# A change to a kernel

A Trainium2 kernel in Tile. Each change is traced through the code before it is run; then its result is given, and at the end why.

## The inputs

From the reference program:

~~~python
D_MODEL = 1024
BATCH = 1
SEQ = 256
DEPTH = 1
N_HEADS = 8
HEAD_DIM = D_MODEL // N_HEADS
ATTN_WIDTH = N_HEADS * HEAD_DIM
MOBA_BLOCK = 256
MOBA_TOPK = 3
Q_CHUNK = 32
ROPE_THETA = 10000.0
SSM_WIDTH = D_MODEL // 2
SSM_GROUP = 16
SSM_GROUPS = SSM_WIDTH // SSM_GROUP
SSM_STATE = 64
DT_MIN = 1e-3
DT_MAX = 1e-1
N_BRANCHES = 2
D_FF = 4 * D_MODEL
RMS_EPS = 1e-6
NEG_BIG = -1e30
IN_WIDTH = 3 * ATTN_WIDTH + SSM_WIDTH + N_BRANCHES * D_MODEL
kernel_name = "hybrid_moba_s5_gated_block"
_drawn_inputs = setup_inputs
def setup_inputs(seed: int = 0) -> dict:
    key = jax.random.key(seed)
    ks = jax.random.split(key, 20)
    f32 = jnp.float32
    nrm = lambda k, s, sc: jax.random.normal(k, s, f32) * sc
    x = jax.random.normal(ks[0], (BATCH, SEQ, D_MODEL), f32)
    norm_mix_g = 1.0 + nrm(ks[1], (DEPTH, D_MODEL), 0.02)
    w_in = nrm(ks[2], (DEPTH, D_MODEL, IN_WIDTH), D_MODEL ** -0.5)
    n_idx = jnp.arange(SSM_STATE, dtype=f32)
    lam_re = -0.5 + nrm(ks[3], (DEPTH, SSM_GROUPS, SSM_STATE), 0.01)
    lam_im = jnp.broadcast_to(math.pi * n_idx, (DEPTH, SSM_GROUPS, SSM_STATE)) \
        + nrm(ks[4], (DEPTH, SSM_GROUPS, SSM_STATE), 0.01)
    log_step = jax.random.uniform(ks[5], (DEPTH, SSM_GROUPS), f32,
                                  math.log(DT_MIN), math.log(DT_MAX))
    b_sc = (2.0 * SSM_GROUP) ** -0.5
    b_re = nrm(ks[6], (DEPTH, SSM_GROUPS, SSM_STATE, SSM_GROUP), b_sc)
    b_im = nrm(ks[7], (DEPTH, SSM_GROUPS, SSM_STATE, SSM_GROUP), b_sc)
    c_sc = (2.0 * SSM_STATE) ** -0.5
    c_re = nrm(ks[8], (DEPTH, SSM_GROUPS, SSM_GROUP, SSM_STATE), c_sc)
    c_im = nrm(ks[9], (DEPTH, SSM_GROUPS, SSM_GROUP, SSM_STATE), c_sc)
    d_skip = nrm(ks[10], (DEPTH, SSM_GROUPS, SSM_GROUP), 1.0)
    w_glu = nrm(ks[11], (DEPTH, SSM_WIDTH, 2 * D_MODEL), SSM_WIDTH ** -0.5)
    w_out = nrm(ks[12], (DEPTH, D_MODEL, D_MODEL), D_MODEL ** -0.5)
    norm_mlp_g = 1.0 + nrm(ks[13], (DEPTH, D_MODEL), 0.02)
    w_up = nrm(ks[14], (DEPTH, D_MODEL, D_FF), D_MODEL ** -0.5)
    w_down = nrm(ks[15], (DEPTH, D_FF, D_MODEL), D_FF ** -0.5)
    norm_final_g = 1.0 + nrm(ks[16], (D_MODEL,), 0.02)
    return {"x": x, "norm_mix_g": norm_mix_g, "w_in": w_in, "lam_re": lam_re,
            "lam_im": lam_im, "log_step": log_step, "b_re": b_re, "b_im": b_im,
            "c_re": c_re, "c_im": c_im, "d_skip": d_skip, "w_glu": w_glu,
            "w_out": w_out, "norm_mlp_g": norm_mlp_g, "w_up": w_up,
            "w_down": w_down, "norm_final_g": norm_final_g}
def setup_inputs(seed=0):
    import zlib
    import numpy as np
    out = dict(_drawn_inputs(seed))
    spreads = {}
    factors = {'norm_mix_g': 8.0,
     'lam_re': 64.0,
     'lam_im': 35.4,
     'log_step': 36.744,
     'b_re': 50.784,
     'b_im': 49.912,
     'c_re': 49.104,
     'c_im': 49.824,
     'norm_mlp_g': 3.09,
     'norm_final_g': 8.179}
    for name, (base, spread) in spreads.items():
        noise = np.random.default_rng([zlib.crc32(name.encode()), seed]).standard_normal(out[name].shape)
        drawn = base * np.exp(spread * noise) if base else spread * noise
        out[name] = __import__('jax').numpy.asarray(drawn.astype(out[name].dtype))
    for name, factor in factors.items():
        out[name] = (out[name] * factor).astype(out[name].dtype)
    return out
~~~

## The kernel

This version passes the check below.

~~~python
import math
from contextlib import ExitStack
import numpy as np
import concourse.bass as bass
from concourse import mybir
F32 = mybir.dt.float32
F32R = mybir.dt.float32r
BF16 = mybir.dt.bfloat16
I32 = mybir.dt.int32
AF = mybir.ActivationFunctionType
ALU = mybir.AluOpType
PSUM = bass.MemoryType.PSUM
P = 128
D = 1024
T = 256
KD = D // P
HEADS = 8
SSM = 512
ST = 16
FF = 4096
EPS = 1e-6
MAGIC = 12582912.0
LOG2E = 1.4426950408889634
LN2_HI = 0.693359375
LN2_LO = -2.12194440e-4
INV_2PI = 1.0 / (2.0 * math.pi)
TWO_PI_1 = 6.28125
TWO_PI_2 = float(np.float32(np.floor((2.0 * math.pi - TWO_PI_1) * 2.0 ** 20) / 2.0 ** 20))
TWO_PI_3 = float(np.float32(2.0 * math.pi - TWO_PI_1 - TWO_PI_2))
TURN = 2.0 * math.pi
RAW, HI, LO = 5, 4, 4
SPLIT_PRIO = 450
HEAT = 12
LAST = 4
QK = 2
ORDER = "V0 V1 P0 T0 T1 T2 T3 X0 K0 S0 G0 K1 Q0 A0 S1 G1 K2 Q1 A1 S2 G2 K3 Q2 A2 S3 G3 Q3 A3 B0 B1 B2 B3 X1"
def build(ctx, tc, dr, out):
    nc = tc.nc
    V, S, G, PE = nc.vector, nc.scalar, nc.gpsimd, nc.tensor
    keep = ctx.enter_context(tc.tile_pool(name="keep", bufs=1))
    ps = ctx.enter_context(tc.tile_pool(name="ps", bufs=1, space=PSUM))
    ph1 = tc.tile_pool(name="ph1", bufs=1)
    p1 = ph1.__enter__()
    def bank(tag, bufs, name):
        return ps.tile([P, 2, T], F32, tag=tag, bufs=bufs, name=name)
    def mm_bank(name):
        return bank("mm", 3, name)
    def att_bank(name):
        return bank("att", 2, name)
    def w_load(src, name):
        raw = keep.tile([P, 1024], F32, tag="raw", bufs=RAW, name=f"raw_{name}")
        nc.sync.dma_start(raw, src)
        return raw
    def w_unit(src, name, raw=None):
        if raw is None:
            raw = w_load(src, name)
        hi = keep.tile([P, 1024], F32R, tag="hi", bufs=HI, name=f"hi_{name}")
        lo = keep.tile([P, 1024], F32R, tag="lo", bufs=LO, name=f"lo_{name}")
        with tc.high_priority(SPLIT_PRIO):
            split(hi, lo, raw)
        return hi, lo
    def split(hi, lo, x):
        S.copy(hi, x)
        V.tensor_sub(lo, x, hi.bitcast(F32))
    def mm3(o, wh, wl, xh, xl, first, last, **kw):
        PE.matmul(o, wh, xh, start=first, stop=False, **kw)
        PE.matmul(o, wh, xl, start=False, stop=False, **kw)
        PE.matmul(o, wl, xh, start=False, stop=last, **kw)
    acts, loads = [], []
    def behind(ins, others):
        for o in others:
            tc.add_manual_dep(ins, o.name, mybir.DependencyInfo(
                mybir.DependencyClass.NoSync, mybir.DependencyReason.DATA), reason="table set")
    def use_set(func):
        load = S.preload_act_table(func).ins
        behind(load, acts + loads)
        acts.clear()
        loads[:] = [load]
    def act(*args, **kw):
        ins = S.activation(*args, **kw).ins
        behind(ins, loads)
        acts.append(ins)
    use_set(AF.Sin)
    par = keep.tile([P, 68], F32, name="par")
    nc.sync.dma_start(par, dr["par"])
    g_mix, g_mlp, dsk = par[:, 0:8], par[:, 8:16], par[:, 16:20]
    lre, lim, lst = par[:, 20:36], par[:, 36:52], par[:, 52:68]
    xT = p1.tile([P, KD, T], F32, tag="v", name="xT")
    u_raw = []
    for c in range(4):
        raw = keep.tile([P, 1024], F32, tag="raw", bufs=RAW, name=f"raw_u{c}")
        if c:
            nc.sync.dma_start(xT[:, 2 * c : 2 * c + 2, :], dr["xT"][:, 2 * c : 2 * c + 2, :])
        for k2 in range(2):
            if c == 0:
                nc.sync.dma_start(xT[:, k2, :], dr["xT"][:, k2, :])
            nc.sync.dma_start(raw[:, k2 * 512 : (k2 + 1) * 512],
                              dr["w_u"][c, :, k2 * 512 : (k2 + 1) * 512])
        u_raw.append(raw)
    early = {0: w_load(dr["w_in"][0], "v00")}
    cst = keep.tile([P, 896], F32, name="cst")
    nc.sync.dma_start(cst, dr["cst"])
    cos_c, sin_c, tpos = cst[:, 0:256], cst[:, 256:512], cst[:, 512:640]
    ident, tri = cst[:, 640:768], cst[:, 768:896]
    ones = keep.tile([P, 1], F32, name="ones")
    V.memset(ones, 1.0)
    half_pi = keep.tile([P, 1], F32, name="half_pi")
    V.memset(half_pi, math.pi / 2)
    quarter = keep.tile([P, 1], F32, name="quarter")
    V.memset(quarter, 0.25)
    heat = p1.tile([P, 512], BF16, tag="sw", name="heat")
    V.memset(heat, 0.0)
    hot = att_bank("hot").rearrange("p a b -> p (a b)")
    for i in range(HEAT):
        PE.matmul(hot, heat[:, 0:P], heat, start=True, stop=True)
    xgh = keep.tile([P, KD, T], F32R, tag="xh", name="xgh")
    xgl = keep.tile([P, KD, T], F32R, tag="xl", name="xgl")
    sq = p1.tile([P, KD, T], F32, tag="yhl", name="sq")
    u_acc = [bank("x", 2, f"u{c}") for c in range(2)]
    for c in range(4):
        wh = keep.tile([P, 1024], F32R, tag="hi", bufs=HI, name=f"hi_u{c}")
        wl = keep.tile([P, 1024], F32R, tag="lo", bufs=LO, name=f"lo_u{c}")
        for k2 in range(2):
            k, cols = 2 * c + k2, slice(k2 * 512, (k2 + 1) * 512)
            S.activation(xgh[:, k, :], xT[:, k, :], AF.Copy, scale=g_mix[:, k : k + 1])
            V.scalar_tensor_tensor(xgl[:, k, :], xT[:, k, :], g_mix[:, k : k + 1],
                                   xgh[:, k, :].bitcast(F32), op0=ALU.mult, op1=ALU.subtract)
            split(wh[:, cols], wl[:, cols], u_raw[c][:, cols])
            for m in range(4):
                w = slice(k2 * 512 + m * P, k2 * 512 + (m + 1) * P)
                mm3(u_acc[m // 2][:, m % 2, :], wh[:, w], wl[:, w], xgh[:, k, :], xgl[:, k, :],
                    k == 0 and m % 2 == 0, k == KD - 1, skip_group_check=True)
    for c in range(4):
        S.activation(sq[:, 2 * c : 2 * c + 2, :], xT[:, 2 * c : 2 * c + 2, :], AF.Square)
        if c:
            V.tensor_add(sq[:, 0:2, :], sq[:, 0:2, :], sq[:, 2 * c : 2 * c + 2, :])
    def rsqrt(eng, dst, m, tmp):
        V.tensor_scalar(tmp.bitcast(I32), m.bitcast(I32), 1, None, op0=ALU.logical_shift_right)
        V.tensor_scalar(dst.bitcast(I32), tmp.bitcast(I32), -1.0, 1597463007.0,
                        op0=ALU.mult, op1=ALU.add)
        eng.tensor_scalar(m, m, -0.5, None, op0=ALU.mult)
        for _ in range(3):
            eng.tensor_mul(tmp, dst, dst)
            eng.tensor_mul(tmp, tmp, m)
            eng.tensor_scalar(tmp, tmp, 1.5, None, op0=ALU.add)
            eng.tensor_mul(dst, tmp, dst)
    ms = att_bank("ms")
    for h in range(2):
        for i in range(2):
            PE.matmul(ms[:, 0, h : h + 1], sq[:, i, h * P : (h + 1) * P], ones,
                      start=(i == 0), stop=(i == 1))
    rsm = p1.tile([P, 6], F32, name="rsm")
    V.tensor_scalar(rsm[:, 0:2], ms[:, 0, 0:2], 1.0 / D, EPS, op0=ALU.mult, op1=ALU.add)
    rs_tok = rsm[:, 2:4]
    rsqrt(G, rs_tok, rsm[:, 0:2], rsm[:, 4:6])
    rs_ps = att_bank("rs_ps")
    for h in range(2):
        PE.matmul(rs_ps[:, 0, h * P : (h + 1) * P], rs_tok[:, h : h + 1].to_broadcast([P, P]),
                  ident, start=True, stop=True)
    rs = p1.tile([P, T], F32, name="rs")
    S.copy(rs, rs_ps[:, 0, :])
    rs_bc = rs.unsqueeze(1).to_broadcast([P, 2, T])
    rcos = p1.tile([P, T], F32, name="rcos")
    rsin = p1.tile([P, T], F32, name="rsin")
    u = p1.tile([P, 4, 2, P], F32, name="u")
    U2 = p1.tile([P, 8, P + 2], F32, name="U2")
    G.memset(U2, 0.0)
    def by_parity(ap):
        return ap.rearrange("p a (j e) -> p a e j", e=2)
    rs_par = rs.rearrange("p (j e) -> p e j", e=2).unsqueeze(1).to_broadcast([P, 2, 2, P])
    for c in range(2):
        V.tensor_mul(u[:, 2 * c : 2 * c + 2], by_parity(u_acc[c]), rs_par)
    V.tensor_mul(rcos, cos_c, rs)
    V.tensor_mul(rsin, sin_c, rs)
    for q in range(4):
        for e in range(2):
            r = 64 * (q % 2) + 32 * e
            dst = U2[r : r + 32, :, e : e + P].rearrange("p (m h) j -> p m h j", h=2)
            nc.scalar.dma_start(dst[:, :, q // 2, :], u[32 * q : 32 * (q + 1), :, e, :])
    def in_unit(i, name):
        return w_unit(dr["w_in"][i], f"{name}_{i}", early.get(i))
    def proj_pair(first, name):
        acc = mm_bank(name)
        for j in range(2):
            wh, wl = in_unit(first + j, name)
            for k in range(KD):
                mm3(acc[:, j, :], wh[:, k * P : (k + 1) * P], wl[:, k * P : (k + 1) * P],
                    xgh[:, k, :], xgl[:, k, :], k == 0, k == KD - 1)
        return acc
    ident_b = p1.tile([P, P], BF16, name="ident_b")
    G.tensor_copy(ident_b, ident)
    tri_b = p1.tile([P, P], BF16, name="tri_b")
    G.tensor_copy(tri_b, tri)
    v = p1.tile([P, 2, D], F32, tag="v", name="v")
    rcos_b = rcos.unsqueeze(1).to_broadcast([P, 2, T])
    rsin_b = rsin.unsqueeze(1).to_broadcast([P, 2, T])
    def v_chunk(c):
        acc = [mm_bank(f"v{c}{h}").rearrange("p a b -> p (a b)") for h in range(2)]
        for kk_ in range(4):
            wh, wl = in_unit(4 * c + kk_, "v")
            for k2 in range(2):
                k = 2 * kk_ + k2
                w2h, w2l = wh[:, k2 * 512 : (k2 + 1) * 512], wl[:, k2 * 512 : (k2 + 1) * 512]
                for hf in range(2):
                    xh, xl = xgh[:, k, hf * P : (hf + 1) * P], xgl[:, k, hf * P : (hf + 1) * P]
                    PE.matmul(acc[hf], xh, w2h, start=(k == 0), stop=False)
                    PE.matmul(acc[hf], xh, w2l, start=False, stop=False)
                    PE.matmul(acc[hf], xl, w2h, start=False, stop=(k == KD - 1))
        for hf in range(2):
            S.activation(v[:, hf, c * 512 : (c + 1) * 512], acc[hf], AF.Copy,
                         scale=rs_tok[:, hf : hf + 1])
    def rope(acc, name):
        sw = p1.tile([P, 2, T], F32, tag="sw", name="sw")
        S.copy(sw[0:64], acc[64:128])
        S.copy(sw[64:128], acc[0:64])
        o = p1.tile([P, 2, T], F32, tag=name, bufs=QK, name=name)
        V.tensor_mul(o, acc, rcos_b)
        V.tensor_mul(sw, sw, rsin_b)
        V.tensor_add(o, o, sw)
        return o
    scale = P ** -0.5
    mixA = p1.tile([P, KD, T], F32, name="mixA")
    def attn_head(q, k, j):
        s = att_bank("s").rearrange("p a b -> p (a b)")
        PE.matmul(s[:, 0:128], q[:, j, 0:128], k[:, j, 0:128], start=True, stop=False,
                  skip_group_check=True)
        PE.matmul(s[:, 0:128], ident_b, tri_b, start=False, stop=True, skip_group_check=True)
        PE.matmul(s[:, 128:384], q[:, j, 128:256], k[:, j, :], start=True, stop=False,
                  skip_group_check=True)
        PE.matmul(s[:, 256:384], ident_b, tri_b, start=False, stop=True, skip_group_check=True)
        st = p1.tile([P, 6], F32, tag="st", bufs=2, name="st")
        V.tensor_reduce(st[:, 0:1], s[:, 0:128], axis=mybir.AxisListType.X, op=ALU.max)
        V.tensor_reduce(st[:, 1:2], s[:, 128:384], axis=mybir.AxisListType.X, op=ALU.max)
        V.tensor_scalar(st[:, 0:2], st[:, 0:2], -scale, None, op0=ALU.mult)
        pr = p1.tile([P, 384], F32, tag="pr", bufs=2, name="pr")
        act(pr[:, 0:128], s[:, 0:128], AF.Exp, bias=st[:, 0:1], scale=scale,
                     accum_out=st[:, 2:3])
        act(pr[:, 128:384], s[:, 128:384], AF.Exp, bias=st[:, 1:2], scale=scale,
                     accum_out=st[:, 3:4])
        V.reciprocal(st[:, 4:6], st[:, 2:4])
        S.activation(pr[:, 0:128], pr[:, 0:128], AF.Copy, scale=st[:, 4:5])
        S.activation(pr[:, 128:384], pr[:, 128:384], AF.Copy, scale=st[:, 5:6])
        return pr
    def attn_pt(pr):
        pt = att_bank("pt").rearrange("p a b -> p (a b)")
        for i in range(3):
            PE.transpose(pt[:, i * P : (i + 1) * P], pr[:, i * P : (i + 1) * P], ident)
        pts = p1.tile([P, 384], F32, tag="pts", bufs=2, name="pts")
        S.copy(pts, pt[:, 0:384])
        return pts
    def attn_out(hp, prs, tha):
        pts = [attn_pt(x) for x in prs]
        o = att_bank("o")
        for j in range(2):
            hd = 2 * hp + j
            PE.matmul(o[:, j, :], v[:, 0, hd * P : (hd + 1) * P], pts[j][:, 0:256],
                      start=True, stop=False, skip_group_check=True)
            PE.matmul(o[:, j, 128:256], v[:, 1, hd * P : (hd + 1) * P], pts[j][:, 256:384],
                      start=False, stop=True, skip_group_check=True)
        V.scalar_tensor_tensor(mixA[:, 2 * hp : 2 * hp + 2, :], tha, 1.0, o,
                               op0=ALU.add, op1=ALU.mult)
    def gate(first, dst):
        acc = proj_pair(first, "g")
        V.tensor_mul(dst, acc, rs_bc)
        act(dst, dst, AF.Tanh, scale=0.5)
    def prepare():
        bpad = p1.tile([P, 2, ST, 32], F32, tag="sg2", name="bpad")
        tc.keep_in_program_order(
            nc.sync.dma_start(bpad, dr["bpad"].rearrange("p (c a b) -> p c a b", c=2, b=32)))
        bc = p1.tile([P, 4, ST, 16], F32, tag="craw", name="bc")
        tc.keep_in_program_order(
            nc.sync.dma_start(bc, dr["bc"].rearrange("p (c a b) -> p c a b", c=4, b=16)))
        cnt = [0]
        def t16(dt=F32):
            cnt[0] += 1
            return p1.tile([P, ST], dt, name=f"s{cnt[0]}")
        def ts(x, s1, op0, s2=None, op1=None, o=None):
            o = t16() if o is None else o
            if op1 is None:
                V.tensor_scalar(o, x, s1, None, op0=op0)
            else:
                V.tensor_scalar(o, x, s1, s2, op0=op0, op1=op1)
            return o
        def tt(a, b, op):
            o = t16()
            V.tensor_tensor(o, a, b, op=op)
            return o
        def stt(a, s, b, op0, op1):
            o = t16()
            V.scalar_tensor_tensor(o, a, s, b, op0=op0, op1=op1)
            return o
        def horner(z, coefs, last):
            p = ts(z, coefs[0], ALU.mult)
            for c in coefs[1:]:
                p = stt(p, c, z, ALU.add, ALU.mult)
            return stt(p, 1.0, last, ALU.add, ALU.mult) if last is not None else p
        def exp16(x):
            xc = ts(x, -88.0, ALU.max, 88.7, ALU.min)
            k = ts(ts(xc, LOG2E, ALU.mult, MAGIC, ALU.add), MAGIC, ALU.subtract)
            r = stt(k, -LN2_HI, xc, ALU.mult, ALU.add)
            r = stt(k, -LN2_LO, r, ALU.mult, ALU.add)
            p = horner(r, [1 / 5040, 1 / 720, 1 / 120, 1 / 24, 1 / 6, 0.5, 1.0], None)
            bits = ts(k, 127.0, ALU.add, 8388608.0, ALU.mult, o=t16(I32))
            return stt(p, 1.0, bits.bitcast(F32), ALU.add, ALU.mult)
        step = exp16(lst)
        mag = exp16(tt(lre, step, ALU.mult))
        th = tt(lim, step, ALU.mult)
        kk = ts(ts(th, INV_2PI, ALU.mult, MAGIC, ALU.add), MAGIC, ALU.subtract)
        th = stt(kk, -TWO_PI_1, th, ALU.mult, ALU.add)
        th = stt(kk, -TWO_PI_2, th, ALU.mult, ALU.add)
        th = stt(kk, -TWO_PI_3, th, ALU.mult, ALU.add)
        turn = ts(th, INV_2PI, ALU.mult)
        turn_hi = t16(F32R)
        V.tensor_copy(turn_hi, turn)
        turn_hi = turn_hi.bitcast(F32)
        turn_nlo = tt(turn_hi, turn, ALU.subtract)
        h = ts(th, 0.5, ALU.mult)
        z = tt(h, h, ALU.mult)
        fact = math.factorial
        sh = horner(z, [(-1.0) ** (n // 2) / fact(n) for n in (13, 11, 9, 7, 5, 3)], h)
        ch = ts(horner(z, [(-1.0) ** (n // 2) / fact(n) for n in (12, 10, 8, 6, 4, 2)], None),
                1.0, ALU.add)
        ms2 = tt(mag, sh, ALU.mult)
        mag2 = tt(mag, mag, ALU.mult)
        n_r = stt(tt(ms2, sh, ALU.mult), -2.0, ts(mag, 1.0, ALU.subtract), ALU.mult, ALU.add)
        n_i = stt(ms2, 2.0, ch, ALU.mult, ALU.mult)
        a_r, a_i = ts(n_r, 1.0, ALU.add), n_i
        rden = t16()
        V.reciprocal(rden, tt(tt(lre, lre, ALU.mult), tt(lim, lim, ALU.mult), ALU.add))
        c_r = tt(tt(tt(n_r, lre, ALU.mult), tt(n_i, lim, ALU.mult), ALU.add), rden, ALU.mult)
        c_i = tt(tt(tt(n_i, lre, ALU.mult), tt(n_r, lim, ALU.mult), ALU.subtract), rden, ALU.mult)
        def wide(x):
            return x.unsqueeze(2).to_broadcast([P, ST, 16])
        def compact(name):
            return p1.tile([P, ST, 16], F32, tag=name, name=name)
        def cmul(o_r, o_i, x_r, x_i, y_r, y_i, neg_i):
            w = compact("cw")
            V.tensor_mul(o_r, x_r, wide(y_r))
            V.tensor_mul(w, x_i, wide(y_i))
            (V.tensor_add if neg_i else V.tensor_sub)(o_r, o_r, w)
            V.tensor_mul(o_i, x_i, wide(y_r))
            V.tensor_mul(w, x_r, wide(y_i))
            (V.tensor_sub if neg_i else V.tensor_add)(o_i, o_i, w)
        def place(dst, k, src):
            for g in range(2):
                r = slice(64 * g, 64 * (g + 1))
                G.tensor_scalar(dst[r, :, k + 16 * g : k + 16 * (g + 1)], src[r], 1.0, None,
                                    op0=ALU.mult)
        Bs = [p1.tile([P, ST, 64], F32, tag=f"y{c}", name=f"Bs{c}") for c in range(2)]
        ab = [compact(f"ab{c}") for c in range(2)]
        cmul(ab[0], ab[1], bc[:, 0], bc[:, 1], a_r, a_i, False)
        for c in range(2):
            G.memset(Bs[c], 0.0)
            G.tensor_scalar(Bs[c][:, :, 0:32], bpad[:, c], 1.0, None, op0=ALU.mult)
            place(Bs[c], 32, ab[c])
        W2 = [keep.tile([P, 2, 8, P], F32, tag=f"b4{c}", name=f"W2{c}") for c in range(2)]
        for c in range(2):
            G.memset(W2[c], 0.0)
            bsp = Bs[c].rearrange("p (a b) k -> p a (b k)", b=2)
            for hf in range(2):
                tp = att_bank("bt").rearrange("p a b -> p (a b)")
                for i in range(4):
                    PE.transpose(tp[:, i * P : (i + 1) * P], bsp[:, 4 * hf + i, :], ident)
                tp = tp.rearrange("p (a b) -> p a b", b=P)
                for j in range(2):
                    r = slice(64 * j, 64 * (j + 1))
                    S.copy(W2[c][r, j, 4 * hf : 4 * hf + 4, :], tp[r])
        Wr = p1.tile([P, ST, 64], F32, name="Wr")
        nWi = p1.tile([P, ST, 64], F32, name="nWi")
        G.memset(Wr, 0.0)
        G.memset(nWi, 0.0)
        V.tensor_scalar(bc[:, 3], bc[:, 3], -1.0, None, op0=ALU.mult)
        cc = [compact(f"ab{c}") for c in range(2)]
        cmul(cc[0], cc[1], bc[:, 2], bc[:, 3], c_r, c_i, True)
        place(Wr, 0, cc[0])
        place(nWi, 0, cc[1])
        ca = [p1.tile([P, 384], F32, tag="pr", bufs=2, name=f"ca{c}")[:, 0:256].rearrange(
            "p (a b) -> p a b", b=16) for c in range(2)]
        cmul(ca[0], ca[1], cc[0], cc[1], a_r, a_i, True)
        place(Wr, 32, ca[0])
        place(nWi, 32, ca[1])
        Dt = p1.tile([P, 8, P], F32, tag="craw", name="Dt")
        G.memset(Dt, 0.0)
        dps = att_bank("dps").rearrange("p a b -> p (a b)").rearrange("p (m b) -> p m b", m=4)
        for m in range(4):
            for c, w_ in enumerate((Wr, nWi)):
                PE.matmul(dps[:, m, :], bpad[:, c, 4 * m : 4 * m + 4, :].rearrange("p a b -> p (a b)"),
                          w_[:, 4 * m : 4 * m + 4, 0:32], start=(c == 0), stop=(c == 1))
        for q in range(4):
            r = 64 * (q % 2) + 32
            dst = Dt[r : r + 32, :, r : r + 32].rearrange("p (m h) j -> p m h j", h=2)
            S.copy(dst[:, :, q // 2, :], dps[32 * q : 32 * (q + 1), :, 32 * q : 32 * (q + 1)])
        return W2, Wr, nWi, Dt, mag2, turn_hi, turn_nlo
    ssm = []
    yT = p1.tile([P, 4, 2, P], F32, tag="y0", name="yT")
    ysb = p1.tile([P, 4, 2, P], F32, tag="y1", name="ysb")
    def rot(name, bufs=1):
        return p1.tile([P, 4, P], F32, tag=name, bufs=bufs, name=name)
    def tables(m):
        turn_hi, turn_nlo = ssm[5:]
        uhi, ang = rot("ra"), rot("rb")
        for q in range(4):
            t = 4 * m + q
            S.activation(uhi[:, q, :], tpos, AF.Copy, scale=turn_hi[:, t : t + 1])
        V.tensor_scalar(ang, uhi, -0.1, MAGIC, op0=ALU.add, op1=ALU.add)
        V.scalar_tensor_tensor(ang, ang, MAGIC, uhi, op0=ALU.subtract, op1=ALU.subtract)
        for q in range(4):
            t = 4 * m + q
            V.scalar_tensor_tensor(ang[:, q, :], tpos, turn_nlo[:, t : t + 1], ang[:, q, :],
                                   op0=ALU.mult, op1=ALU.add)
        cs, sn = rot("cs", 4), rot("sn", 4)
        S.activation(cs, ang, AF.Abs)
        S.activation(sn, ang, AF.Abs, bias=quarter)
        act(cs, cs, AF.Sin, scale=-TURN, bias=half_pi)
        act(sn, sn, AF.Sin, scale=-TURN, bias=half_pi)
        return cs, sn
    tabs = {}
    def ssm_quad(m):
        W2, Wr, nWi, Dt, mag2 = ssm[:5]
        cs, sn = tabs.pop(m)
        xr, xi = [bank("x", 2, n).rearrange("p a b -> p (a b)").rearrange("p (q j) -> p q j", q=4)
                  for n in ("xr", "xi")]
        for dst, w_ in ((xr, W2[0]), (xi, W2[1])):
            for q in range(4):
                p = 2 * m + q // 2
                PE.matmul(dst[:, q, :], w_[:, q % 2, p, :], U2[:, p, 0:P], start=True, stop=True)
        a, b, c, d = rot("ra"), rot("rb"), rot("rc"), rot("rd")
        V.tensor_mul(a, xr, cs)
        V.tensor_mul(b, xi, sn)
        V.tensor_add(a, a, b)
        V.tensor_mul(c, xi, cs)
        V.tensor_mul(d, xr, sn)
        V.tensor_sub(c, c, d)
        for q in range(4):
            t = 4 * m + q
            g = mag2[:, t : t + 1].to_broadcast([P, P])
            V.tensor_tensor_scan(b[:, q, :], g, a[:, q, :], 0.0, op0=ALU.mult, op1=ALU.add)
            V.tensor_tensor_scan(d[:, q, :], g, c[:, q, :], 0.0, op0=ALU.mult, op1=ALU.add)
        sr, si, w = rot("sr"), rot("si"), rot("sw_")
        V.tensor_mul(sr, b, cs)
        V.tensor_mul(w, d, sn)
        V.tensor_sub(sr, sr, w)
        V.tensor_mul(si, b, sn)
        V.tensor_mul(w, d, cs)
        V.tensor_add(si, si, w)
        y = bank("y", 1, "y")
        for h in range(2):
            p = 2 * m + h
            PE.matmul(y[:, h, 0:P], Dt[:, p, :], U2[:, p, 1 : P + 1], start=(h == 0), stop=False,
                      skip_group_check=True)
        for i, (w_, s_) in enumerate(((Wr, sr), (nWi, si))):
            for h in range(2):
                for j in range(2):
                    q = 2 * h + j
                    PE.matmul(y[64 * j : 64 * (j + 1), h, 0:P], w_[:, 4 * m + q, :], s_[:, q, :],
                              start=False, stop=(i == 1), skip_group_check=True)
        if m < 3:
            S.copy(ysb[:, m], y[:, :, 0:P])
        for q in range(4):
            for e in range(2):
                r = 64 * (q % 2) + 32 * e
                dst = yT[32 * q : 32 * (q + 1), m, e, :]
                if m < 3:
                    nc.scalar.dma_start(dst, ysb[r : r + 32, m, q // 2, :])
                else:
                    (S.copy if e else V.tensor_copy)(dst, y[r : r + 32, q // 2, 0:P])
        V.scalar_tensor_tensor(yT[:, m], u[:, m], dsk[:, m : m + 1], yT[:, m],
                               op0=ALU.mult, op1=ALU.add)
    thb, qk, prs, tha = [None] * 4, {}, {}, {}
    for step in ORDER.split():
        part, n = step[0], int(step[1])
        if part == "V":
            v_chunk(n)
        elif part == "P":
            ssm.extend(prepare())
        elif part == "T":
            tabs[n] = tables(n)
        elif part == "X":
            use_set((AF.Exp, AF.Gelu_apprx_tanh, AF.Sin)[n])
        elif part == "K":
            qk[n] = (rope(proj_pair(8 + 6 * n, "q"), "q"), rope(proj_pair(10 + 6 * n, "k"), "k"))
        elif part == "S":
            q, k = qk.pop(n)
            prs[n] = [attn_head(q, k, j) for j in range(2)]
        elif part == "G":
            tha[n] = p1.tile([P, 2, T], F32, tag="tha", bufs=2, name="tha")
            gate(12 + 6 * n, tha[n])
        elif part == "A":
            attn_out(n, prs.pop(n), tha.pop(n))
        elif part == "Q":
            ssm_quad(n)
        elif part == "B":
            thb[n] = p1.tile([P, 2, T], F32, tag=("cs", "sn")[n // 2], bufs=4, name=f"thb{n}")
            gate(32 + 2 * n, thb[n])
    yhl = p1.tile([P, KD, T], F32R, tag="yhl", name="yhl")
    yflat = yT.rearrange("p m e j -> p m (e j)")
    for m in range(4):
        act(yflat[:, m, :], yflat[:, m, :], AF.Gelu_apprx_tanh)
        split(yhl[:, m, :], yhl[:, 4 + m, :], yflat[:, m, :])
    mxh = keep.tile([P, KD, T], F32R, tag="b40", name="mxh")
    mxl = keep.tile([P, KD, T], F32R, tag="b41", name="mxl")
    for m in range(KD):
        wh, wl = w_unit(dr["w_glu"][m], f"glu{m}")
        acc = mm_bank(f"glu{m}")
        for j in (1, 0):
            for k in range(4):
                o = (2 * k + j) * P
                mm3(acc[:, j, :], wh[:, o : o + P], wl[:, o : o + P],
                    yhl[:, k, :], yhl[:, 4 + k, :], k == 0, k == 3)
        sg = p1.tile([P, T], F32, tag="sg", bufs=2, name="sg")
        act(sg, acc[:, 1, :], AF.Tanh, scale=0.5)
        V.scalar_tensor_tensor(sg, sg, 1.0, acc[:, 0, :], op0=ALU.add, op1=ALU.mult)
        tb = thb[m // 2][:, m % 2, :]
        V.scalar_tensor_tensor(tb, tb, 1.0,
                               sg.rearrange("p (e j) -> p j e", e=2), op0=ALU.add, op1=ALU.mult)
        V.scalar_tensor_tensor(mixA[:, m, :], tb, 0.5, mixA[:, m, :],
                               op0=ALU.mult, op1=ALU.add)
        split(mxh[:, m, :], mxl[:, m, :], mixA[:, m, :])
    ph1.__exit__(None, None, None)
    p2 = ctx.enter_context(tc.tile_pool(name="ph2", bufs=1))
    xT = p2.tile([P, KD, T], F32, name="xT2")
    nc.sync.dma_start(xT, dr["xT"])
    accs = [mm_bank(f"wo{i}") for i in range(3)] + [bank("y", 1, "wo3")]
    for k in range(KD):
        wh, wl = w_unit(dr["w_out"][k], f"wo{k}")
        for m in range(KD):
            mm3(accs[m // 2][:, m % 2, :], wh[:, m * P : (m + 1) * P], wl[:, m * P : (m + 1) * P],
                mxh[:, k, :], mxl[:, k, :], k == 0 and m % 2 == 0, k == KD - 1,
                skip_group_check=True)
    x2h = keep.tile([P, KD, T], F32R, tag="xh", name="x2h")
    x2l = keep.tile([P, KD, T], F32R, tag="xl", name="x2l")
    for i in range(4):
        xc = xT[:, 2 * i : 2 * i + 2, :]
        V.scalar_tensor_tensor(xc, accs[i], 0.5, xc, op0=ALU.mult, op1=ALU.add)
        for m in (2 * i, 2 * i + 1):
            S.activation(x2h[:, m, :], xT[:, m, :], AF.Copy, scale=g_mlp[:, m : m + 1])
            V.scalar_tensor_tensor(x2l[:, m, :], xT[:, m, :], g_mlp[:, m : m + 1],
                                   x2h[:, m, :].bitcast(F32), op0=ALU.mult, op1=ALU.subtract)
    hh = p2.tile([P, FF // P, T], F32R, name="hh")
    hl = p2.tile([P, FF // P, T], F32R, name="hl")
    def up_pair(i):
        acc = mm_bank(f"up{i}")
        for j in range(2):
            wh, wl = w_unit(dr["w_up"][2 * i + j], f"up{i}{j}")
            for k in range(KD):
                mm3(acc[:, j, :], wh[:, k * P : (k + 1) * P], wl[:, k * P : (k + 1) * P],
                    x2h[:, k, :], x2l[:, k, :], k == 0, k == KD - 1)
        hr = p2.tile([P, 2, T], F32, tag="hr", bufs=2, name="hr")
        S.activation(hr, acc, AF.Relu)
        V.tensor_mul(hr, hr, hr)
        split(hh[:, 2 * i : 2 * i + 2, :], hl[:, 2 * i : 2 * i + 2, :], hr)
    gfin = p2.tile([P, D], F32, name="gfin")
    nc.scalar.dma_start(gfin, dr["gfin"].partition_broadcast(P))
    x2t = p2.tile([P, 2, D], F32, name="x2t")
    sq2 = p2.tile([P, D], F32, name="sq2")
    st2 = p2.tile([P, 16], F32, name="st2")
    def tok_major():
        for hf in range(2):
            for c in range(2):
                tp = att_bank("tp").rearrange("p a b -> p (a b)")
                for i in range(4):
                    PE.transpose(tp[:, i * P : (i + 1) * P],
                                 xT[:, 4 * c + i, hf * P : (hf + 1) * P], ident)
                S.copy(x2t[:, hf, c * 512 : (c + 1) * 512], tp)
            S.activation(sq2, x2t[:, hf, :], AF.Square, accum_out=st2[:, hf : hf + 1])
        V.tensor_scalar(st2[:, 2:4], st2[:, 0:2], 1.0 / D, EPS, op0=ALU.mult, op1=ALU.add)
        V.reciprocal(st2[:, 4:6], st2[:, 2:4])
    for i in range(16):
        up_pair(i)
        if i == 2:
            tok_major()
    r2 = st2[:, 4:6]
    x3 = x2t
    fin = p2.tile([P, 2, D], F32, name="fin")
    use_set(AF.Sqrt)
    def down(acc, wh, wl, kk_, hf, c0, n):
        for k2 in range(2):
            k = 2 * kk_ + k2
            w = slice(k2 * 512 + c0, k2 * 512 + c0 + n)
            xh, xl = hh[:, k, hf * P : (hf + 1) * P], hl[:, k, hf * P : (hf + 1) * P]
            PE.matmul(acc, xh, wh[:, w], start=(k == 0), stop=False, skip_group_check=True)
            PE.matmul(acc, xh, wl[:, w], start=False, stop=False, skip_group_check=True)
            PE.matmul(acc, xl, wh[:, w], start=False, stop=(k == 31), skip_group_check=True)
    def residual(acc, hf, c0, n, slot):
        cols = slice(c0, c0 + n)
        V.scalar_tensor_tensor(x3[:, hf, cols], acc, r2[:, hf : hf + 1], x3[:, hf, cols],
                               op0=ALU.mult, op1=ALU.add)
        S.activation(sq2[:, 0:n], x3[:, hf, cols], AF.Square, accum_out=ssq[:, hf, slot : slot + 1])
        V.tensor_mul(fin[:, hf, cols], x3[:, hf, cols], gfin[:, cols])
    def finish(hf, slots):
        tot, rt, m, w = (st2[:, 6 + 4 * hf + i : 7 + 4 * hf + i] for i in range(4))
        V.tensor_reduce(tot, ssq[:, hf, 0:slots], axis=mybir.AxisListType.X, op=ALU.add)
        act(w, tot, AF.Sqrt, scale=1.0 / D, bias=eps_t)
        V.tensor_scalar(m, tot, -0.5 / D, -0.5 * EPS, op0=ALU.mult, op1=ALU.add)
        V.reciprocal(rt, w)
        V.tensor_mul(w, rt, rt)
        V.tensor_scalar(w, w, m, 1.5, op0=ALU.mult, op1=ALU.add)
        V.tensor_mul(rt, rt, w)
        rows = slice(hf * P, (hf + 1) * P)
        V.tensor_scalar(fin[:, hf, 512:], fin[:, hf, 512:], rt, None, op0=ALU.mult)
        nc.sync.dma_start(out[rows, 512:], fin[:, hf, 512:])
        S.activation(fin[:, hf, 0:512], fin[:, hf, 0:512], AF.Copy, scale=rt)
        nc.scalar.dma_start(out[rows, 0:512], fin[:, hf, 0:512])
    ssq = p2.tile([P, 2, 4], F32, name="ssq")
    eps_t = p2.tile([P, 1], F32, name="eps_t")
    V.memset(eps_t, EPS)
    for c in range(2):
        acc = [mm_bank(f"dn{c}{h}").rearrange("p a b -> p (a b)") for h in range(2 - c)]
        if c:
            quart = [bank("x", 2, f"dnq{i}")[:, 0, :] for i in range(2)]
        units = []
        for kk_ in range(16):
            wh, wl = w_unit(dr["w_down"][c, kk_], f"dn{c}{kk_}")
            if c == 0:
                for hf in range(2):
                    down(acc[hf], wh, wl, kk_, hf, 0, 512)
            elif kk_ < 16 - LAST:
                down(acc[0], wh, wl, kk_, 0, 0, 512)
                for i in range(2):
                    down(quart[i], wh, wl, kk_, 1, i * T, T)
            else:
                units.append((wh, wl, kk_))
        if c == 0:
            for hf in range(2):
                residual(acc[hf], hf, 0, 512, 0)
            continue
        for un in units:
            down(acc[0], *un, 0, 0, 512)
        residual(acc[0], 0, 512, 512, 1)
        finish(0, 2)
        for i in range(2):
            for un in units:
                down(quart[i], *un, 1, i * T, T)
            residual(quart[i], 1, 512 + i * T, T, 1 + i)
        finish(1, 3)
def _layout(inp):
    f = np.float32
    a = {k: np.asarray(v)[0] if k not in ("norm_final_g",) else np.asarray(v)
         for k, v in inp.items()}
    def tiles(w, cols):
        return w.reshape(KD, P, -1, cols).transpose(2, 1, 0, 3)
    w_in = a["w_in"]
    seg = {"q": tiles(w_in[:, 0:1024], P), "k": tiles(w_in[:, 1024:2048], P),
           "ga": tiles(w_in[:, 3584:4608], P),
           "gb": tiles(w_in[:, 4608:5632], P)}
    wv = w_in[:, 2048:3072].reshape(4, 2, P, 2, 512).transpose(3, 0, 2, 1, 4)
    parts = [wv.reshape(8, P, 1024)]
    for hp in range(4):
        for n in ("q", "k", "ga"):
            parts.append(seg[n][2 * hp : 2 * hp + 2].reshape(2, P, 1024))
    parts.append(seg["gb"].reshape(8, P, 1024))
    wu = w_in[:, 3072:3584].reshape(4, 2, P, 512).transpose(0, 2, 1, 3)
    glu = a["w_glu"].reshape(4, P, 2, 8, P).transpose(3, 1, 0, 2, 4)
    up = tiles(a["w_up"], P)
    down = a["w_down"].reshape(16, 2, P, 2, 512).transpose(3, 0, 2, 1, 4)
    def chan(x):
        return x.reshape(-1, P).T
    def state(x):
        return x.reshape(ST, 2, 64).transpose(1, 2, 0).reshape(P, ST)
    par = np.concatenate(
        [chan(a["norm_mix_g"]), chan(a["norm_mlp_g"]), chan(a["d_skip"].reshape(-1)),
         state(a["lam_re"]), state(a["lam_im"]),
         state(np.repeat(a["log_step"][:, None], 64, axis=1))], axis=1)
    bpad = np.zeros((2, 64, 2, ST, 2, 16), f)
    bc = np.zeros((2, 64, 4, ST, 16), f)
    for c, n in enumerate(("b_re", "b_im")):
        w = a[n].reshape(ST, 2, 64, 16)
        for g in range(2):
            bpad[g, :, c, :, g, :] = bc[g, :, c] = w[:, g].transpose(1, 0, 2)
    for c, n in enumerate(("c_re", "c_im")):
        w = a[n].reshape(ST, 2, 16, 64)
        for g in range(2):
            bc[g, :, 2 + c] = w[:, g].transpose(2, 0, 1)
    bpad, bc = bpad.reshape(P, 1024), bc.reshape(P, 1024)
    inv = 10000.0 ** (-np.arange(64, dtype=np.float64) / 64)
    ang = (np.arange(T, dtype=f)[None, :] * inv.astype(f)[:, None]).astype(f).astype(np.float64)
    cos, sin = np.cos(ang), np.sin(ang)
    tri = np.where(np.arange(P)[None, :] > np.arange(P)[:, None], -1e30, 0.0)
    cst = np.concatenate(
        [cos, cos, -sin, sin, np.zeros((0, 256))], axis=0).reshape(2, P, 256)
    cst = np.concatenate(
        [cst[0], cst[1], np.broadcast_to(np.arange(0, T, 2), (P, P)), np.eye(P), tri], axis=1)
    return {
        "xT": a["x"].T.reshape(KD, P, T).transpose(1, 0, 2),
        "par": par, "cst": cst.astype(f), "bpad": bpad, "bc": bc,
        "w_u": wu.reshape(4, P, 1024),
        "w_in": np.concatenate(parts, axis=0),
        "w_glu": glu.reshape(8, P, 1024), "w_out": a["w_out"].reshape(8, P, 1024),
        "w_up": up.reshape(32, P, 1024), "w_down": down.reshape(2, 16, P, 1024),
        "gfin": a["norm_final_g"],
    }
def kernel(**inputs):
    import concourse.bacc as bacc
    import concourse.tile as tile
    from concourse.bass_utils import run_bass_kernel_spmd
    arrays = {k: np.ascontiguousarray(v) for k, v in _layout(inputs).items()}
    nc = bacc.Bacc("TRN2", target_bir_lowering=False, num_devices=1)
    dr = {k: nc.dram_tensor(k, a.shape, F32, kind="ExternalInput").ap()
          for k, a in arrays.items()}
    out = nc.dram_tensor("out", (T, D), F32, kind="ExternalOutput").ap()
    with tile.TileContext(nc, schedule_with_timeline_sim=True) as tc:
        with ExitStack() as ctx:
            build(ctx, tc, dr, out)
    r = run_bass_kernel_spmd(nc, [arrays], core_ids=[0])
    return r.results[0]["out"].reshape(1, T, D)
~~~

## The check

Each version is built for the chip and then run in the instruction-level simulator with its race detector on. The run must end, and the outputs must be finite and agree with the reference within bounds. A version can fail by a data race, a semaphore race, a deadlock, NaN or inf, wrong values, a read of memory that it has not written, or a refusal by the build. The simulator fills memory that was never written with NaN and refuses most reads of bytes that still belong to an earlier tile. Tile gives a tile its slot at its first write; tiles of one tag take their slots in the order in which the code first writes them, while other ready work may be reordered; a deadlock over slots is found when the kernel is built.

## Change 1, to the kernel above

~~~diff
--- before.py
+++ after.py
@@ -353,18 +353,14 @@
             G.memset(Bs[c], 0.0)
             G.tensor_scalar(Bs[c][:, :, 0:32], bpad[:, c], 1.0, None, op0=ALU.mult)
             place(Bs[c], 32, ab[c])
-        W2 = [keep.tile([P, 2, 8, P], F32, tag=f"b4{c}", name=f"W2{c}") for c in range(2)]
+        W2 = [keep.tile([P, 8, P], F32, tag=f"b4{c}", name=f"W2{c}") for c in range(2)]
         for c in range(2):
-            G.memset(W2[c], 0.0)
             bsp = Bs[c].rearrange("p (a b) k -> p a (b k)", b=2)
             for hf in range(2):
                 tp = att_bank("bt").rearrange("p a b -> p (a b)")
                 for i in range(4):
                     PE.transpose(tp[:, i * P : (i + 1) * P], bsp[:, 4 * hf + i, :], ident)
-                tp = tp.rearrange("p (a b) -> p a b", b=P)
-                for j in range(2):
-                    r = slice(64 * j, 64 * (j + 1))
-                    S.copy(W2[c][r, j, 4 * hf : 4 * hf + 4, :], tp[r])
+                S.copy(W2[c][:, 4 * hf : 4 * hf + 4, :], tp.rearrange("p (a b) -> p a b", b=P))
         Wr = p1.tile([P, ST, 64], F32, name="Wr")
         nWi = p1.tile([P, ST, 64], F32, name="nWi")
         G.memset(Wr, 0.0)
@@ -420,10 +416,14 @@
         cs, sn = tabs.pop(m)
         xr, xi = [bank("x", 2, n).rearrange("p a b -> p (a b)").rearrange("p (q j) -> p q j", q=4)
                   for n in ("xr", "xi")]
-        for dst, w_ in ((xr, W2[0]), (xi, W2[1])):
-            for q in range(4):
-                p = 2 * m + q // 2
-                PE.matmul(dst[:, q, :], w_[:, q % 2, p, :], U2[:, p, 0:P], start=True, stop=True)
+        for h in range(2):
+            p = 2 * m + h
+            for i in range(2):
+                for j in range(2):
+                    dst, w_ = ((xr, W2[0]), (xi, W2[1]))[i ^ j]
+                    r = slice(64 * j, 64 * (j + 1))
+                    PE.matmul(dst[:, 2 * h + j, :], w_[r, p, :], U2[r, p, 0:P],
+                              start=True, stop=True)
         a, b, c, d = rot("ra"), rot("rb"), rot("rc"), rot("rd")
         V.tensor_mul(a, xr, cs)
         V.tensor_mul(b, xi, sn)
~~~

### Trace

1. The hunks.
- Hunk 1a: `W2[c]` shrinks from `[P, 2, 8, P]` to `[P, 8, P]`, tags `b40`/`b41` in `keep`.
- Hunk 1b: `G.memset(W2[c], 0.0)` is removed.
- Hunk 1c: two half-partition copies per `hf` become one `S.copy` of all of `tp` (tag `att`) into `W2[c][:, 4*hf:4*hf+4, :]`.
- Hunk 2: the eight K=128 matmuls into `xr`, `xi` (tag `x`, bufs 2) become eight K=64 matmuls on partitions `r` of `W2` and `U2`, in a new order chosen by `i ^ j`.

2. Space. `W2[c]` falls from 8192 to 4096 bytes per partition. The tags also hold `mxh` and `mxl`, `[P, KD, T]` = 8192 bytes, so slot size is unchanged.

3. Is all of `W2` written without the memset? `tp` is `[P, 512]`, filled by four transposes of `bsp[:, 4*hf+i, :]`, each `[128, 128]` since `(b k)` = 2 × 64. `Bs[c]` is fully memset first. The copy for hf = 0 writes planes 0–3, the one for hf = 1 planes 4–7, on all 128 partitions. The reads `w_[r, p, :]` with p = 2m + h run from 0 (m = 0, h = 0) to 7 (m = 3, h = 1). Every byte read has a writer under the name `W2{c}`.

4. Waits lost with the memset. It was the first write of `W2[c]`, which is the first tile of its tag, so no release had to precede it. The first write is now the `S.copy`, ordered behind the transposes by its read of `tp`. `mxh`/`mxl` still take the slot after the last matmul reading `W2`. The copy reads fp32 from PSUM on ScalarE and writes SBUF, shape `[P, 4, 128]` on both sides, which is legal.

5. Values. Before, `W2[c][:, j, p, :]` held `tp` rows 64j..64j+63 and zeros elsewhere, and output q used j = q % 2, p = 2m + q // 2. The K=128 product was therefore the sum over rows 64j..64j+63 only. Now `dst[:, 2h + j, :]` = `W2[r, p, :].T @ U2[r, p, 0:P]` with the same rows; q = 2h + j gives q // 2 = h and q % 2 = j. The sums agree, and `U2` is written whole by `G.memset(U2, 0.0)`.

6. Coverage of `i ^ j`, and issue order for one quad:
- M1: h0, i0, j0: `xr` cols 0–127, rows 0–63
- M2: h0, i0, j1: `xi` cols 128–255, rows 64–127
- M3: h0, i1, j0: `xi` cols 0–127, rows 0–63
- M4: h0, i1, j1: `xr` cols 128–255, rows 64–127
- M5: h1, i0, j0: `xr` cols 256–383, rows 0–63
- M6: `xi` cols 384–511, rows 64–127
- M7: `xi` cols 256–383, rows 0–63
- M8: `xr` cols 384–511, rows 64–127

All four q of both tiles are written once. The pattern is the same for m = 0, 2 and 3; only p moves.

7. Written-bits. Each matmul has `start=True, stop=True`. The Trainium skill, "PSUM — Partial Sum Buffer", states that a first matmul clears bits, not data, over its bank. Nothing accumulates here, so earlier columns survive.

8. Operand legality. `w_[r, p, :]` and `U2[r, p, 0:P]` start on the same partition, 0 or 64, and the output starts at PSUM partition 0 with 128 partitions. That is a row tile at (0, 0) or (64, 0) with K = 64, M = 128, N = 128. No operand rule is broken.

9. Banks. `bank` allocates `[P, 2, T]` fp32 = 2048 bytes per partition, one whole bank. `xr` is one bank and `xi` another. Each output spans all four quadrants. So each bank now receives writes from row tile 0 and from row tile 64: `xr` from M1, M5 (tile 0) and M4, M8 (tile 64); `xi` from M3, M7 (tile 0) and M2, M6 (tile 64). Before the change every writer used the whole array, one tile.

10. Can two such writes be in flight together? The Trainium skill, "TensorE: Matmul & The Clock Gate", states that matmuls start and end in program order, but that those on distinct row groups run concurrently, starting a few nanoseconds apart. Program order then gives no exclusion. Taking neighbours in pairs:
- M1/M2: different row tiles, banks `xr`/`xi`. Separate banks, clean.
- M2/M3: row tiles 64 and 0, both bank `xi`. Conflict.
- M3/M4: different tiles, `xi`/`xr`. Clean.
- M4/M5: row tiles 64 and 0, both bank `xr`. Conflict.
- M6/M7: row tiles 64 and 0, both bank `xi`. Conflict.

The XOR separates banks inside one i, but across the step of i or h it puts the two row tiles on one bank back to back.

11. Does anything order M2 before M3? Both write the tile `xi`, in disjoint columns, so there is no byte dependency. Tile serializes same-bank pairs from two different engines, while two TensorE instructions get queue order only, which does not suffice across row tiles. The kernel adds no manual dependency here; `behind` is used only for table loads. A semaphore wait on M3 for its own inputs does not help: `W2[1]` and `U2` are long complete by Q0, and the `xi` slot was obtained at M2. The PSUM page cited in step 7 states that different row tiles may not access one bank at the same time, that software has to synchronise them, and that such writes raise the collision error even on trn2 measurements with few columns. Disjoint columns do not avoid it, since the unit is bank × quadrant.

12. Could another order avoid it? The scheduler may reorder ready work or slip projection matmuls in between. Any order still has both row tiles writing each bank with no semaphore between them, and all eight become ready nearly together once the two `x` slots are free. The pairs stay unsynchronised. Whether the builder refuses such a pair at build time is not shown in the printed lines.

13. Remaining places. The `y` matmuls use K=128 with column tiles `y[64*j : ...]`, unchanged. The row-tiled matmuls neighbour full-array matmuls that write other tiles, hence other banks. Tag `x` still runs `u0`, `u1`, then `xr`, `xi` per quad, then `dnq0`, `dnq1`, with `xr` first written before `xi` (M1, M2), so slot order holds and no cycle appears. The VectorE readers wait on all writers of each tile.

14. Weighing. Values, coverage, space and slot order are sound. The one fault is TensorE writes from row tiles 0 and 64 into one PSUM bank with queue order only, first at M2/M3 on `xi` in `ssm_quad(0)` and again in every quad. The forecast is a PSUM bank conflict reported as a data race. The remaining chance of a pass lies in the detector not flagging this pattern.

Verdict before the run: it fails with a data race (chance of passing: 27 in 100).

### Result

The version failed with a data race.

~~~text
PsumBankConflict: PSUM bank conflict (core 0): PE WRITE(xi_1141) and the earlier PE WRITE(xi_1141) both use PSUM bank 3, partitions 0-31, and nothing orders them: the earlier instruction is PE instruction #500 and engine PE is only synchronized with PE instructions through #414. PSUM collision: two Tensor Engine matmuls from different row tiles (stationary operands at SBUF partitions 64 and 0, tiling mode 64x128) write the same PSUM bank quadrant (partitions 0-127 and 0-127) without ordering. The PE array runs different row tiles of one tiling mode concurrently; on trn2 this is NRT error 1004 (PSUM_COLLISION) at 4 or more fp32 columns per matmul and silently wrong sums at 1-2 columns.
Prior Instruction I-1143 :  PE Matmult wait:S[DMAHW0_49]>=80 out=[dt.float32@xi_1141_set+128:[[512, 128], [1, 128]]] in=[dt.float32@U2_288_set+66560:[[1040, 64], [1, 128]], dt.float32@W21_630_set+65536:[[1024, 64], [1, 128]]] start_tensor_calc=True stop_tensor_calc=True tile_size=(64, 128) tile_position=(64, 0) 
Current Instruction I-1144 :  PE Matmult out=[dt.float32@xi_1141_set:[[512, 128], [1, 128]]] in=[dt.float32@U2_288_set:[[1040, 64], [1, 128]], dt.float32@W21_630_set:[[1024, 64], [1, 128]]] start_tensor_calc=True stop_tensor_calc=True tile_size=(64, 128) tile_position=(0, 0) 
~~~

## Trying a fix

Steps 9 to 11 of the trace found this fault. I-1143 is M2 (row tile 64, `xi` from column 128) and I-1144 is M3 (row tile 0, `xi` from column 0), both in PSUM bank 3. Each bank needs a single row tile; selecting the tile by `j` supplies that.

~~~diff
--- before.py
+++ after.py
@@ -415,20 +415,22 @@
         W2, Wr, nWi, Dt, mag2 = ssm[:5]
         cs, sn = tabs.pop(m)
-        xr, xi = [bank("x", 2, n).rearrange("p a b -> p (a b)").rearrange("p (q j) -> p q j", q=4)
-                  for n in ("xr", "xi")]
+        xs = [bank("x", 2, n).rearrange("p a (h k) -> p a h k", h=2) for n in ("x0", "x1")]
         for h in range(2):
             p = 2 * m + h
             for i in range(2):
                 for j in range(2):
-                    dst, w_ = ((xr, W2[0]), (xi, W2[1]))[i ^ j]
                     r = slice(64 * j, 64 * (j + 1))
-                    PE.matmul(dst[:, 2 * h + j, :], w_[r, p, :], U2[r, p, 0:P],
+                    PE.matmul(xs[j][:, i, h, :], W2[i][r, p, :], U2[r, p, 0:P],
                               start=True, stop=True)
         a, b, c, d = rot("ra"), rot("rb"), rot("rc"), rot("rd")
-        V.tensor_mul(a, xr, cs)
-        V.tensor_mul(b, xi, sn)
+        for j in range(2):
+            aj, bj, cj, dj, csj, snj = [x.rearrange("p (h j) k -> p j h k", j=2)[:, j]
+                                        for x in (a, b, c, d, cs, sn)]
+            xr, xi = xs[j][:, 0], xs[j][:, 1]
+            V.tensor_mul(aj, xr, csj)
+            V.tensor_mul(bj, xi, snj)
+            V.tensor_mul(cj, xi, csj)
+            V.tensor_mul(dj, xr, snj)
         V.tensor_add(a, a, b)
-        V.tensor_mul(c, xi, cs)
-        V.tensor_mul(d, xr, sn)
         V.tensor_sub(c, c, d)
         for q in range(4):
~~~

`xs[0]` takes only row tile 0 and `xs[1]` only row tile 64. Each holds 2 × 2 × 128 = 512 fp32 columns, exactly one bank, so tag `x` keeps two slots. A later quad reuses a slot only after the VectorE reads, which wait for its matmuls. The four products become eight halves with q = 2h + j, so the values stay. The new risk is a slip in the strided views or a collision elsewhere; both look small. Chance of passing: 90 in 100.

The patched version passed the check.

The check passed: the simulator raised no bank conflict, and the outputs stayed within bounds (the patched version was not run on a chip). The patch cures the fault, since each `xs[j]` bank now has one row tile as its writer, and it adds no wait between the matmuls. The try's sentence that each bank needs a single row tile is stricter than the rule: two row tiles may share a bank if a semaphore wait keeps their writes apart. It keeps the compact `W2` and the K=64 matmuls, and gives up four whole-tile VectorE products for eight halves. The printed code shows no other place to mend.

## Why change 1 failed

The rule comes from the Trainium skill, "PSUM — Partial Sum Buffer": different row tiles may not use one bank at once, and software must synchronise them. In the passing kernel each of these matmuls used all 128 rows, so there were no two row tiles to separate.

A chip would be harmed: that page reports error 1004 at 4 or more fp32 columns per matmul, and N is 128 here.

The trace in hindsight. Step 10 decided it with its pair M2/M3, and step 11's finding that nothing orders M2 before M3 is confirmed by the message. Step 11 overstates one clause: at 1–2 fp32 columns the page reports silently wrong sums, not an error; with N = 128 the forecast is unaffected. Step 12 left open whether the builder refuses the pair; the result settles it, since the kernel was built and the simulator reported the conflict. Step 14's doubt about the detector is settled too. The message also bears out step 14's `ssm_quad(0)`: the `U2` offset 66560 is 64 rows of 1040 elements and the `W21` offset 65536 is 64 rows of 1024, so both operands of I-1143 read plane p = 0, which only m = 0 and h = 0 give. The pairs M4/M5 and M6/M7 were not reported; the patched version has neither on a shared bank, since each bank takes one `j`.

To carry over. When a zero-padded K=128 matmul is replaced by matmuls on partition slices, list for each PSUM bank and quadrant which row tiles write it. Row tiles of one tiling mode that write the same quadrant of a bank need separate banks, or a wait or an explicit drain between their writes; alternating the issue order or using disjoint columns does not separate them.
